# Start-up of the routed-expert loop: gating of the GpSimd limits table, the initial contents of `y`, and the first credit on `bank0_read`

A Trainium2 kernel in raw Bass, reviewed for correctness before it was run.

## The reference

~~~python
import math
import jax, jax.numpy as jnp
from jax import lax
import numpy as np
D_MODEL = 1024
BATCH = 1
SEQ = 256
DEPTH = 2
N_MIXERS = 2
N_DIFF = (DEPTH + 1) // 2
N_RET = DEPTH // 2
DA_HEADS = 8
DA_HEAD_DIM = 64
DA_V_DIM = 2 * DA_HEAD_DIM
Q_BLOCK = 128
RET_HEADS = 4
RET_DK = 256
RET_DV = 512
RET_CHUNK = 128
N_EXPERTS = 64
TOP_K = 8
N_GROUPS = 8
TOPK_GROUPS = 4
EXPERT_FF = 256
SHARED_FF = 256
ROUTED_SCALE = 2.5
DISPATCH_BLOCK = 128
EPS = 1e-6
kernel_name = "hybrid_diffattn_retnet_moe_adaln"
def rmsnorm(x, g):
    xf = x.astype(jnp.float32)
    y = xf * lax.rsqrt(jnp.mean(xf * xf, axis=-1, keepdims=True) + EPS)
    return (y * g.astype(jnp.float32)).astype(x.dtype)
def alibi_slopes(n_heads):
    return 2.0 ** (-8.0 * jnp.arange(1, n_heads + 1, dtype=jnp.float32) / n_heads)
def diff_attention(xn, w_in, w_out, lq1, lk1, lq2, lk2, subln_g, layer_idx):
    B, S, _ = xn.shape
    H, dh, dv = DA_HEADS, DA_HEAD_DIM, DA_V_DIM
    proj = xn @ w_in
    q, k, v = jnp.split(proj, [2 * H * dh, 4 * H * dh], axis=-1)
    q = q.reshape(B, S, 2 * H, dh).transpose(0, 2, 1, 3) * (dh ** -0.5)
    k = k.reshape(B, S, 2 * H, dh).transpose(0, 2, 1, 3)
    v = v.reshape(B, S, H, dv).transpose(0, 2, 1, 3)
    lam_init = 0.8 - 0.6 * math.exp(-0.3 * layer_idx)
    lam = (jnp.exp(jnp.sum(lq1.astype(jnp.float32) * lk1.astype(jnp.float32)))
           - jnp.exp(jnp.sum(lq2.astype(jnp.float32) * lk2.astype(jnp.float32))) + lam_init)
    slopes2 = jnp.repeat(alibi_slopes(H), 2)
    n_blk = S // Q_BLOCK
    q_blocks = q.reshape(B, 2 * H, n_blk, Q_BLOCK, dh).transpose(2, 0, 1, 3, 4)
    kpos = jnp.arange(S)
    def one_block(args):
        qb, b_idx = args
        qpos = b_idx * Q_BLOCK + jnp.arange(Q_BLOCK)
        dist = (qpos[:, None] - kpos[None, :]).astype(jnp.float32)
        s = jnp.einsum('bhqd,bhkd->bhqk', qb, k).astype(jnp.float32) - slopes2[:, None, None] * dist
        s = jnp.where(dist >= 0, s, -jnp.inf)
        p = jax.nn.softmax(s, axis=-1).reshape(B, H, 2, Q_BLOCK, S)
        a = p[:, :, 0] - lam * p[:, :, 1]
        return jnp.einsum('bhqk,bhkv->bhqv', a.astype(v.dtype), v)
    o = lax.map(one_block, (q_blocks, jnp.arange(n_blk)))
    o = o.transpose(1, 0, 3, 2, 4).reshape(B, S, H, dv)
    o = rmsnorm(o, subln_g) * (1.0 - lam_init)
    return o.reshape(B, S, H * dv) @ w_out
def retention(xn, w_in, w_out, gn_g):
    B, S, _ = xn.shape
    H, dk, dv, C = RET_HEADS, RET_DK, RET_DV, RET_CHUNK
    n_c = S // C
    proj = (xn @ w_in).astype(jnp.float32)
    q, k, v, g = jnp.split(proj, [H * dk, 2 * H * dk, 2 * H * dk + H * dv], axis=-1)
    q = q.reshape(B, n_c, C, H, dk).transpose(1, 0, 3, 2, 4)
    k = k.reshape(B, n_c, C, H, dk).transpose(1, 0, 3, 2, 4) * (dk ** -0.5)
    v = v.reshape(B, n_c, C, H, dv).transpose(1, 0, 3, 2, 4)
    log_g = jnp.log1p(-(2.0 ** (-5.0 - jnp.arange(H, dtype=jnp.float32))))
    idx = jnp.arange(C, dtype=jnp.float32)
    diff = idx[:, None] - idx[None, :]
    decay = jnp.where(diff >= 0, jnp.exp(log_g[:, None, None] * jnp.maximum(diff, 0.0)), 0.0)
    zeta = jnp.exp(log_g[:, None] * (C - 1 - idx))
    xi = jnp.exp(log_g[:, None] * (idx + 1))
    g_c = jnp.exp(log_g * C)
    def step(R, inp):
        qc, kc, vc = inp
        inner = jnp.einsum('bhid,bhjd->bhij', qc, kc) * decay
        o = (jnp.einsum('bhij,bhjv->bhiv', inner, vc)
             + jnp.einsum('bhid,bhdv->bhiv', qc, R) * xi[:, :, None])
        R = g_c[:, None, None] * R + jnp.einsum('bhjd,bhjv->bhdv', kc * zeta[:, :, None], vc)
        return R, o
    R0 = jnp.zeros((B, H, dk, dv), jnp.float32)
    _, o = lax.scan(step, R0, (q, k, v))
    o = o.transpose(1, 0, 3, 2, 4).reshape(B, S, H, dv)
    o = rmsnorm(o, gn_g.reshape(H, dv))
    y = jax.nn.silu(g) * o.reshape(B, S, H * dv)
    return y.astype(xn.dtype) @ w_out
def moe(xm, router_w, router_b, w1, w3, w2, s_w1, s_w3, s_w2):
    B, S, D = xm.shape
    T = B * S
    E, K, BLK = N_EXPERTS, TOP_K, DISPATCH_BLOCK
    xt = xm.reshape(T, D)
    scores = jax.nn.sigmoid((xt @ router_w).astype(jnp.float32))
    choice = scores + router_b.astype(jnp.float32)
    grp = choice.reshape(T, N_GROUPS, E // N_GROUPS)
    grp_score = lax.top_k(grp, 2)[0].sum(-1)
    _, grp_idx = lax.top_k(grp_score, TOPK_GROUPS)
    grp_mask = jax.nn.one_hot(grp_idx, N_GROUPS, dtype=jnp.float32).sum(1) > 0
    choice = jnp.where(jnp.repeat(grp_mask, E // N_GROUPS, axis=1), choice, -jnp.inf)
    _, top_idx = lax.top_k(choice, K)
    top_w = jnp.take_along_axis(scores, top_idx, axis=1)
    top_w = top_w / jnp.sum(top_w, axis=-1, keepdims=True) * ROUTED_SCALE
    A = T * K
    flat_e = top_idx.reshape(A).astype(jnp.int32)
    flat_tok = jnp.arange(A, dtype=jnp.int32) // K
    flat_w = top_w.reshape(A)
    order = jnp.argsort(flat_e)
    e_s, tok_s, w_s = flat_e[order], flat_tok[order], flat_w[order]
    counts = jnp.bincount(flat_e, length=E).astype(jnp.int32)
    starts = jnp.cumsum(counts) - counts
    pad_counts = (counts + BLK - 1) // BLK * BLK
    pad_ends = jnp.cumsum(pad_counts)
    pad_starts = pad_ends - pad_counts
    dest = pad_starts[e_s] + jnp.arange(A, dtype=jnp.int32) - starts[e_s]
    n_blocks = -(-A // BLK) + E
    P = n_blocks * BLK
    buf_tok = jnp.full((P,), T, jnp.int32).at[dest].set(tok_s)
    buf_w = jnp.zeros((P,), jnp.float32).at[dest].set(w_s)
    blk_e = jnp.minimum(jnp.searchsorted(pad_ends, jnp.arange(n_blocks, dtype=jnp.int32) * BLK,
                                         side='right'), E - 1)
    x_pad = jnp.concatenate([xt, jnp.zeros((1, D), xt.dtype)], axis=0)
    def blk_step(acc, inp):
        tok, wgt, e = inp
        xb = x_pad[tok]
        h = jax.nn.silu(xb @ w1[e]) * (xb @ w3[e])
        yb = (h @ w2[e]) * wgt[:, None].astype(xb.dtype)
        return acc.at[tok].add(yb), None
    acc0 = jnp.zeros((T + 1, D), xt.dtype)
    acc, _ = lax.scan(blk_step, acc0,
                      (buf_tok.reshape(n_blocks, BLK), buf_w.reshape(n_blocks, BLK), blk_e))
    shared = (jax.nn.silu(xt @ s_w1) * (xt @ s_w3)) @ s_w2
    return (acc[:T] + shared).reshape(B, S, D)
def setup_inputs(seed: int = 0) -> dict:
    key = jax.random.key(seed)
    ks = jax.random.split(key, 25)
    D, F, SF, E = D_MODEL, EXPERT_FF, SHARED_FF, N_EXPERTS
    nrm = lambda k, shape, s: jax.random.normal(k, shape, jnp.float32) * s
    gain = lambda k, shape: 1.0 + 0.02 * jax.random.normal(k, shape, jnp.float32)
    ret_in = 2 * RET_HEADS * RET_DK + 2 * RET_HEADS * RET_DV
    return {
        "x": nrm(ks[0], (BATCH, SEQ, D), 1.0),
        "c": nrm(ks[1], (BATCH, D), 1.0),
        "norm_mix": gain(ks[2], (DEPTH, D)),
        "norm_ffn": gain(ks[3], (DEPTH, D)),
        "ada_w": nrm(ks[4], (DEPTH, D, 6 * D), 0.5 * D ** -0.5),
        "ada_b": nrm(ks[5], (DEPTH, 6 * D), 0.02),
        "da_w_in": nrm(ks[6], (N_DIFF, D, 6 * DA_HEADS * DA_HEAD_DIM), D ** -0.5),
        "da_w_out": nrm(ks[7], (N_DIFF, DA_HEADS * DA_V_DIM, D), (DA_HEADS * DA_V_DIM) ** -0.5),
        "da_lq1": nrm(ks[8], (N_DIFF, DA_HEAD_DIM), 0.1),
        "da_lk1": nrm(ks[9], (N_DIFF, DA_HEAD_DIM), 0.1),
        "da_lq2": nrm(ks[10], (N_DIFF, DA_HEAD_DIM), 0.1),
        "da_lk2": nrm(ks[11], (N_DIFF, DA_HEAD_DIM), 0.1),
        "da_subln": gain(ks[12], (N_DIFF, DA_V_DIM)),
        "ret_w_in": nrm(ks[13], (N_RET, D, ret_in), D ** -0.5),
        "ret_w_out": nrm(ks[14], (N_RET, RET_HEADS * RET_DV, D), (RET_HEADS * RET_DV) ** -0.5),
        "ret_gn": gain(ks[15], (N_RET, RET_HEADS * RET_DV)),
        "router_w": nrm(ks[16], (DEPTH, D, E), D ** -0.5),
        "router_b": nrm(ks[17], (DEPTH, E), 0.01),
        "exp_w1": nrm(ks[18], (DEPTH, E, D, F), D ** -0.5),
        "exp_w3": nrm(ks[19], (DEPTH, E, D, F), D ** -0.5),
        "exp_w2": nrm(ks[20], (DEPTH, E, F, D), F ** -0.5),
        "sh_w1": nrm(ks[21], (DEPTH, D, SF), D ** -0.5),
        "sh_w3": nrm(ks[22], (DEPTH, D, SF), D ** -0.5),
        "sh_w2": nrm(ks[23], (DEPTH, SF, D), SF ** -0.5),
        "final_norm": gain(ks[24], (D,)),
    }
def reference(x, c, norm_mix, norm_ffn, ada_w, ada_b, da_w_in, da_w_out, da_lq1, da_lk1,
              da_lq2, da_lk2, da_subln, ret_w_in, ret_w_out, ret_gn, router_w, router_b,
              exp_w1, exp_w3, exp_w2, sh_w1, sh_w3, sh_w2, final_norm):
    for i in range(DEPTH):
        mod = jax.nn.silu(c) @ ada_w[i] + ada_b[i]
        sh_a, sc_a, g_a, sh_f, sc_f, g_f = jnp.split(mod[:, None, :], 6, axis=-1)
        h = rmsnorm(x, norm_mix[i]) * (1.0 + sc_a) + sh_a
        j = i // N_MIXERS
        if i % N_MIXERS == 0:
            y = diff_attention(h, da_w_in[j], da_w_out[j], da_lq1[j], da_lk1[j],
                               da_lq2[j], da_lk2[j], da_subln[j], i)
        else:
            y = retention(h, ret_w_in[j], ret_w_out[j], ret_gn[j])
        x = x + g_a * y
        h = rmsnorm(x, norm_ffn[i]) * (1.0 + sc_f) + sh_f
        x = x + g_f * moe(h, router_w[i], router_b[i], exp_w1[i], exp_w3[i], exp_w2[i],
                          sh_w1[i], sh_w3[i], sh_w2[i])
    return rmsnorm(x, final_norm)
_drawn_inputs = setup_inputs
def setup_inputs(seed=0):
    import zlib
    import numpy as np
    out = dict(_drawn_inputs(seed))
    spreads = {}
    factors = {'da_lk1': 4.382, 'da_lq2': 4.776, 'ret_gn': 6.727, 'final_norm': 2.847}
    for name, (base, spread) in spreads.items():
        noise = np.random.default_rng([zlib.crc32(name.encode()), seed]).standard_normal(out[name].shape)
        drawn = base * np.exp(spread * noise) if base else spread * noise
        out[name] = __import__('jax').numpy.asarray(drawn.astype(out[name].dtype))
    for name, factor in factors.items():
        out[name] = (out[name] * factor).astype(out[name].dtype)
    return out
~~~

## The kernel before

This version passed the check below.

Parts that the change does not touch are left out, as marked.

~~~python
import math
from contextlib import ExitStack
import concourse.bass as bass
from concourse import mybir
F32 = mybir.dt.float32
BF16 = mybir.dt.bfloat16
F32R = mybir.dt.float32r
I32 = mybir.dt.int32
ALU = mybir.AluOpType
ACT = mybir.ActivationFunctionType
AX_X = mybir.AxisListType.X
P = 128
EPS = 1e-6
RING = 12
TW = 2048
SLOTS = 64
DA_HEADS, DA_DH = 8, 64
RET_HEADS, RET_DK = 4, 256
GROUPS, TOPG, TOPK = 8, 4, 8
ROUTED_SCALE = 2.5
FAR = 1e30
FIRST = 65536.0
LATER = [(1, s) for s in range(4)] + [(0, s) for s in range(2, 6)] + [(1, 4), (1, 5)]
AT_PROJ = [2, 5, 8, 11]
AT_ITEM = [1, 3, 6, 9, 12, 15]
# ... lines 26 to 42 left out
def trunk(nc, x, c, norm_mix, norm_ffn, ada_w, ada_b, da_w_in, da_w_out, da_lq1, da_lk1, da_lq2, da_lk2,
          da_subln, ret_w_in, ret_w_out, ret_gn, router_w, router_b, exp_w1, exp_w3, exp_w2,
          sh_w1, sh_w3, sh_w2, final_norm, out):
    _, T, D = x.shape
    TC, KD = T // P, D // P
    E = router_w.shape[2]
    PAIRS = E // 2
    STEPS = PAIRS // 2
    SHARED_AT = 3
    BIG_RANKS = ((0, 1, 0), (1, 5, 6), (5, 6, 2), (6, 10, 14), (10, 11, 4), (11, STEPS, 22))
    NH = D // 512
    LAM_INIT = 0.8 - 0.6 * math.exp(-0.3 * 0)
    DEPTH = 2
    DA_ITEMS = 2 * DA_HEADS
# ... lines 57 to 60 left out
    with ExitStack() as ctx:
        def sb(name, shape, dt=F32):
            return ctx.enter_context(nc.sbuf_tensor(name, shape, dt))
        def sb2(name, width):
            with nc.sbuf_tensor(name + "_r", [P, width], F32R) as as_f32r:
                pass
            return sb(name, [P, width]), as_f32r
        def sem(name):
            return ctx.enter_context(nc.semaphore(name))
        ring, ring_r = zip(*(sb2(f"ring{i}", 2 * TW) for i in range(RING // 2)))
        X = sb("X", [P, TC, D])
# ... lines 72 to 108 left out
        banks = [ctx.enter_context(nc.psum_tensor(f"bank{i}", [P, 512], F32)) for i in range(8)]
        mod_dram = nc.dram_tensor("mod_dram", [DEPTH, 6, D], F32, kind="Internal").ap()
# ... lines 111 to 147 left out
        S = arena_r[:, 5120:5376]
# ... lines 149 to 151 left out
        ehT = arena[:, 6528:6784].rearrange("p (b n) -> p b n", b=2)
        marks = arena[:, 10210:10212]
        wparts = arena[:, 9760:9952].bitcast(BF16).rearrange("p (e c r) -> p c e r", c=TC, r=3)
        wparts_of = arena[:, 9760:9952].bitcast(BF16)
# ... lines 156 to 218 left out
        scoresT_ready, weights_ready = sem("scoresT_ready"), sem("weights_ready")
        logits_done, scores_ready, chosen_ready, ranks_done, route_ready = (
            sem(n) for n in ("logits_done", "scores_ready", "chosen_ready", "ranks_done", "route_ready"))
        at_rank_ready, experts_placed, limits_ready = (sem(n) for n in ("at_rank_ready", "experts_placed", "limits_ready"))
        sh_gate_up, sh_up, sh_silu, sh_ready, sh_w2_in = (sem(n) for n in ("sh_gate_up", "sh_up", "sh_silu", "sh_ready", "sh_w2_in"))
        U = [{n: sem(f"{n}{l}") for n in (
            "cols_ready", "onehot_ready", "gathered", "xg_lo", "xg_hi", "S_turned", "w_ready", "up_done", "silu_done",
            "eh_ready", "eh_turned", "ehT_ready", "combined", "S_ready", "down0", "down1", "y_hi", "bank0_read",
            "bank1_read", "wsel_ready")}
            for l in range(DEPTH)]
# ... lines 229 to 307 left out
        def _(pool):
# ... lines 309 to 323 left out
            step(nc.gpsimd.memset(upper[:, :], 1.0))
            step(nc.gpsimd.affine_select(out=upper[:, :], in_=upper[:, :], compare_op=ALU.is_gt, fill=0.0, base=0,
                                         pattern=[[1, P]], channel_multiplier=-1))
            nc.gpsimd.memset(ones[:, :], 1.0)
            nc.gpsimd.tensor_copy(ident16[:, :], ident[:, :])
            step(nc.gpsimd.iota(dist[:, :], pattern=[[-1, T]], base=T - P, channel_multiplier=1,
                                allow_small_or_imprecise_dtypes=True))
            step(nc.gpsimd.affine_select(out=dist[:, :], in_=dist[:, :], compare_op=ALU.is_ge, fill=FAR, base=T - P,
                                         pattern=[[-1, T]], channel_multiplier=1))
            nc.gpsimd.iota(slot_no[:, :], pattern=[[1, SLOTS]], base=0, channel_multiplier=0,
                           allow_small_or_imprecise_dtypes=True)
            nc.gpsimd.iota(pass_base[:, 0:4, :], pattern=[[-SLOTS, 4], [0, TC]], base=0, channel_multiplier=0,
                           allow_small_or_imprecise_dtypes=True)
            nc.gpsimd.iota(pass_base[:, 4:12, :], pattern=[[-SLOTS // 2, 8], [0, TC]], base=0, channel_multiplier=0,
                           allow_small_or_imprecise_dtypes=True)
            for first, last, rank0 in BIG_RANKS:
                nc.gpsimd.iota(rank_at[:, first:last, 0:2], pattern=[[2, last - first], [1, 2]], base=rank0, channel_multiplier=0,
                               allow_small_or_imprecise_dtypes=True)
            nc.gpsimd.iota(rank_at[:, :, 2:4], pattern=[[-2, STEPS], [1, 2]], base=E - 2, channel_multiplier=0,
                           allow_small_or_imprecise_dtypes=True)
            nc.gpsimd.iota(expert_id[:, :], pattern=[[0, 2]], base=0, channel_multiplier=1,
                           allow_small_or_imprecise_dtypes=True)
            step(nc.gpsimd.iota(key_row[:, :], pattern=[[-1, E]], base=0, channel_multiplier=0,
                                allow_small_or_imprecise_dtypes=True))
            step(nc.gpsimd.iota(key_col[:, :], pattern=[[0, 1]], base=0, channel_multiplier=-1,
                                allow_small_or_imprecise_dtypes=True))
            for e, key in enumerate((2 * FIRST, FIRST, -FIRST, -2 * FIRST)):
                step(nc.gpsimd.affine_select(out=key_row[:, :], in_=key_row[:, :], compare_op=ALU.not_equal, fill=key, base=-e,
                                             pattern=[[1, E]], channel_multiplier=0))
                step(nc.gpsimd.affine_select(out=key_col[:, :], in_=key_col[:, :], compare_op=ALU.not_equal, fill=key, base=-e,
                                             pattern=[[0, 1]], channel_multiplier=1))
            step(nc.gpsimd.memset(before[:, :, :], 1.0))
            step(nc.gpsimd.affine_select(out=before[:, :, :], in_=before[:, :, :], compare_op=ALU.is_gt, fill=0.0, base=0,
                                         pattern=[[1, GROUPS], [-1, GROUPS]], channel_multiplier=0))
            nc.gpsimd.memset(ret_s[:, :], 0.0).then_inc(pool_consts, 1)
            def store_rows(l, first, at, count):
                pool.wait_ge(rows_ready, at + count)
                for q in range(4):
                    pool.dma_start(mod_dram[l, first:first + count].rearrange("s (q n) -> q s n", q=4)[q:q + 1],
                                   mrow[32 * q:32 * q + 1, at:at + count, :]).then_inc(rows_stored, 16)
            def spread(l, s, done):
                pool.dma_start(gains[:, s, :], mod_dram[l, s:s + 1, :].broadcast_to([P, D])).then_inc(done, 16)
            def turn_mods(l, first):
                pool.dma_start(mod_T[:, l, first:first + 2, :],
                               mod_dram[l, first:first + 2].rearrange("s (p k) -> p s k", k=KD)
                               ).then_inc(mod_T_in[2 * l + first // 3], 16)
            for hd in range(RET_HEADS):
                nc.gpsimd.iota(decay[:, hd, :], pattern=[[1, T]], base=0, channel_multiplier=-1,
                               allow_small_or_imprecise_dtypes=True).then_inc(decay_arg, 1)
            for q in range(4):
                pool.dma_start(browB[32 * q:32 * q + 1, :, :],
                               ada_b[1:2].rearrange("a (s q n) -> q a s n", s=6, q=4)[q]).then_inc(rowsB_in, 16)
                for i, g in enumerate((norm_mix, norm_ffn)):
                    pool.dma_start(nrowB[32 * q:32 * q + 1, i, :], g[1:2, 256 * q:256 * (q + 1)]).then_inc(rowsB_in, 16)
            pool.dma_start(gn[:, :], ret_gn.rearrange("a (c p) -> p (a c)", p=P), allow_slow_non_contiguous=True
                           ).then_inc(late_consts_in, 16)
            for l in range(DEPTH):
                pool.dma_start(rw[:, :, E * l:E * (l + 1)], router_w[l].rearrange("(p k) e -> p k e", k=KD)).then_inc(late_consts_in, 16)
                pool.dma_start(rb[:, l, :], router_b[l:l + 1, :].broadcast_to([P, E])).then_inc(late_consts_in, 16)
            pool.wait_ge(decay_exp, RET_HEADS)
            for hd in range(RET_HEADS):
                ins = nc.gpsimd.affine_select(out=decay[:, hd, :], in_=decay[:, hd, :], compare_op=ALU.is_ge, fill=0.0,
                                              base=0, pattern=[[1, T]], channel_multiplier=-1)
            ins.then_inc(decay_ready, 1)
            pool.wait_ge(proj_done, 12)
            nc.gpsimd.memset(HH[:, 2560:3840], 0.0).then_inc(rows_zero, 1)
            pool.wait_ge(rows_zero, 3)
            for q in range(4):
                pool.dma_start(browA[32 * q:32 * q + 1, :, :],
                               ada_b[0:1].rearrange("a (s q n) -> q a s n", s=6, q=4)[q, :, 2:6]).then_inc(rowsA_in, 16)
                pool.dma_start(nrowA[32 * q:32 * q + 1, 0, :], norm_ffn[0:1, 256 * q:256 * (q + 1)]).then_inc(rowsA_in, 16)
            store_rows(1, 0, 0, 4)
            store_rows(0, 2, 4, 4)
            pool.wait_ge(rows_stored, 128)
            turn_mods(1, 0)
            turn_mods(0, 3)
            spread(0, 2, gates_in)
            spread(0, 5, gates_in)
            store_rows(1, 4, 8, 2)
            pool.wait_ge(rows_stored, 192)
            turn_mods(1, 3)
            pool.wait_ge(x_new, 2)
            spread(1, 2, gate1_in)
            for l in range(DEPTH):
                u = U[l]
                pool.wait_ge(sh_up, l + 1)
                nc.gpsimd.iota(limits[:, :, 0, :], pattern=[[0, STEPS], [SLOTS, 7]], base=SLOTS, channel_multiplier=0,
                               allow_small_or_imprecise_dtypes=True)
                nc.gpsimd.iota(limits[:, :, 1, :], pattern=[[0, STEPS], [SLOTS // 2, 7]], base=SLOTS // 2, channel_multiplier=0,
                               allow_small_or_imprecise_dtypes=True).then_inc(limits_ready, 1)
                nc.gpsimd.memset(y.bitcast(F32), 0.0).then_inc(u["bank0_read"], 1)
                if l == 1:
                    pool.wait_ge(x_new, 6)
                    pool.dma_start(gains[:, 2, :], final_norm.rearrange("(a d) -> a d", a=1).broadcast_to([P, D])
                                   ).then_inc(last_gain, 16)
                pool.wait_ge(route_ready, l + 1)
                unit = pool.alloc_register(f"pool_unit{l}")
                pool.reg_mov(unit, 0)
                with pool.Fori(0, STEPS) as it:
                    for kind in range(2):
                        n = pool.value_load(npass[0:1, bass.ds(it * 2 + kind, 1)], min_val=1, max_val=(4, 8)[kind])
                        pair = [pool.value_load(expert_at[0:1, bass.ds(it * 4 + 2 * kind + j, 1)], min_val=0, max_val=E - 1)
                                for j in range(2)]
                        with pool.Fori(0, n) as i:
                            g = pool.snap(unit, min_val=0, max_val=254)
                            pool.wait_ge(u["S_turned"], g + 1)
                            for j in range(2):
                                ins = nc.gpsimd.tensor_tensor(
                                    rk[:, TC * j:TC * j + TC], rank.rearrange("p e c -> p (e c)")[:, bass.ds(pair[j] * TC, TC)],
                                    pass_base.rearrange("p a b -> p (a b)")[:, bass.ds(i * TC + 4 * TC * kind, TC)], ALU.add)
                            ins.then_inc(u["cols_ready"], 1)
                            pool.wait_ge(u["cols_ready"], g + 1)
                            pool.reg_add(unit, unit, 1)
                            for j in range(2):
                                for tc in range(TC):
                                    m = TC * j + tc
                                    if kind == 0:
                                        ins = nc.gpsimd.tensor_scalar(Pg[:, tc, SLOTS * j:SLOTS * (j + 1)], slot_no[:, :],
                                                                      rk[:, m:m + 1], None, ALU.is_equal)
                                    else:
                                        ins = nc.gpsimd.tensor_scalar(
                                            Pg[:, tc, :].rearrange("p (b j s) -> p j b s", b=2, j=2)[:, j],
                                            slot_no[:, 0:SLOTS // 2].unsqueeze(1).to_broadcast([P, 2, SLOTS // 2]),
                                            rk[:, m:m + 1], None, ALU.is_equal)
                            ins.then_inc(u["onehot_ready"], 1)
                            pool.wait_ge(weights_ready, l + 1)
                            for j in range(2):
                                ins = nc.gpsimd.tensor_copy(wsel_of[:, 6 * j:6 * j + 6], wparts_of[:, bass.ds(pair[j] * 6, 6)])
                            ins.then_inc(u["wsel_ready"], 1)
                if l == 0:
                    pool.wait_ge(out_done, 12)
                    spread(1, 5, gates_in)
        @block.scalar
        def _(act):
            act.dma_start(cT[:, :], c.rearrange("o (p k) -> p (o k)", k=KD)).then_inc(c_in, 16)
            act.dma_start(X[:, :, :], x[0].rearrange("(c p) d -> p c d", p=P)).then_inc(x_in, 16)
            for i, v in enumerate((da_lq1, da_lk1, da_lq2, da_lk2)):
                act.dma_start(lvec[:, i, :], v.broadcast_to([P, DA_DH])).then_inc(consts_in, 16)
            act.dma_start(subg[:, :], da_subln.rearrange("a p -> p a"), allow_slow_non_contiguous=True).then_inc(consts_in, 16)
            act.wait_ge(c_in, 16)
            nc.scalar.activation(cs[:, :], cT[:, :], ACT.Silu).then_inc(c_silu, 1)
            def release(k):
                act.sem_inc(tiles_used, k)
            norms = [0]
            def load_root_table():
                nc.scalar.activation(lexp[:, 0:1], ident[:, 0:1], ACT.Sqrt)
            def norm_stats():
                n = norms[0]
                if n in (2, 4):
                    load_root_table()
                for tc in range(TC):
                    if n == 0:
                        act.wait_ge(x_in, 16)
                    else:
                        act.wait_ge(x_new, TC * (n - 1) + tc + 1)
                    nc.scalar.activation(h[:, tc, :], X[:, tc, :], ACT.Square, accum_out=ss[:, tc:tc + 1]
                                         ).then_inc(sumsq, 1)
                act.wait_ge(meansq, n + 1)
                nc.scalar.activation(rs[:, 0:TC], ss[:, 0:TC], ACT.Sqrt).then_inc(root, 1)
                norms[0] += 1
            def evict_hT():
                n = norms[0] - 1
                act.wait_ge(mod_T_in[n], 1 if n == 0 else 16)
                for m in (0, 2):
                    act.wait_ge(h_turned, 4 * n + m + 1)
                    for kk in range(2):
                        k = 2 * m + kk
                        ins = nc.scalar.activation(hT_full[:, k, :], banks[m][:, T * kk:T * kk + T], ACT.Identity,
                                                   scale=mod_T[:, n // 2, 3 * (n % 2) + 1, k:k + 1],
                                                   bias=mod_T[:, n // 2, 3 * (n % 2), k:k + 1])
                    ins.then_inc(hT_act, 1)
                for m in range(4):
                    if m % 2 == 0:
                        act.wait_ge(hT_act, 2 * n + m // 2 + 1)
                    else:
                        act.wait_ge(hT_dve, 2 * n + m // 2 + 1)
# ... lines 500 to 529 left out
            def moe(l):
# ... lines 531 to 539 left out
                for tc in range(TC):
                    act.wait_ge(rest_ready, TC * l + tc + 1)
                    nc.scalar.copy(parts[:, tc, 1, :], h[:, tc, :]).then_inc(part_mid, 1)
                act.wait_ge(sh_up, l + 1)
                nc.scalar.activation(sg, banks[0][:, :], ACT.Silu).then_inc(sh_silu, 1)
                release(2)
# ... lines 546 to 549 left out
                with act.Fori(0, STEPS) as it:
                    for kind in range(2):
                        n = act.value_load(npass[0:1, bass.ds(it * 2 + kind, 1)], min_val=1, max_val=(4, 8)[kind])
                        F = (256, P)[kind]
# ... lines 554 to 574 left out
            def evict_aT(n):
                act.wait_ge(a_turned, n + 1)
                W = P * (1 + n % 2)
# ... lines 578 to 600 left out
            for n in range(2 * DA_HEADS):
                W = P * (1 + n % 2)
# ... lines 603 to 673 left out
        def _(pe):
# ... lines 675 to 739 left out
            def moe(l):
# ... lines 741 to 747 left out
                for i in range(2):
# ... lines 749 to 756 left out
                    if i == 1:
                        pe.wait_ge(chosen_ready, l + 1)
                        nc.tensor.matmul(banks[3][:, 0:E], upper[:, :], mb[:, 0, :], start=True, stop=True)
                        nc.tensor.matmul(banks[3][:, E:2 * E], ones[:, :], mb[:, 0, :], start=True, stop=False)
# ... lines 761 to 777 left out
                    if i == 0:
                        ins.then_inc(sh_gate_up, 1)
                ins.then_inc(sh_up, 1)
                def shared_down():
                    pe.wait_ge(sh_w2_in, 16 * (l + 1))
# ... lines 783 to 796 left out
                pe.wait_ge(u["S_ready"], 1)
                pe.wait_ge(u["bank0_read"], 1)
                for bank in banks[4:8]:
                    nc.tensor.matmul(bank[:, :], S[:, 0:P], y[:, 0, 0:512], start=True, stop=False, skip_group_check=True)
# ... lines 801 to 805 left out
                def steps_of(it):
                    for kind in range(2):
# ... lines 808 to 811 left out
                        W = P // len(lanes)
# ... lines 813 to 815 left out
                        with pe.Fori(0, n):
                            g = pe.snap(unit, min_val=0, max_val=254)
                            pe.wait_ge(u["onehot_ready"], g + 1)
                            for half in range(2):
                                if half == 1:
                                    pe.wait_ge(u["bank0_read"], g + 1)
                                for kk in range(4):
                                    for tc in range(TC):
# ... lines 824 to 884 left out
                pe.wait_ge(u["S_ready"], total + 1)
                pe.wait_ge(u["bank0_read"], total + 1)
                pe.wait_ge(u["bank1_read"], total + 1)
                combine(0, last=True).then_inc(routed_done, 1)
# ... lines 889 to 997 left out
        def _(dve):
# ... lines 999 to 1022 left out
                    dve.wait_ge(h_turned, 4 * n + m + 1)
                    for kk in range(2):
                        k = 2 * m + kk
                        ins = nc.vector.tensor_scalar(hT_full[:, k, :], banks[m][:, T * kk:T * kk + T],
                                                      mod_T[:, n // 2, 3 * (n % 2) + 1, k:k + 1],
                                                      mod_T[:, n // 2, 3 * (n % 2), k:k + 1], ALU.mult, ALU.add)
                    ins.then_inc(hT_dve, 1)
                for m in range(4):
                    dve.wait_ge(hT_rounded, 4 * n + m + 1)
                    nc.vector.tensor_tensor(hT_lo[:, 2 * m:2 * m + 2, :], hT_full[:, 2 * m:2 * m + 2, :],
                                            hT_hi[:, 2 * m:2 * m + 2, :], ALU.subtract).then_inc(hT_split, 1)
            def low_part(*key):
                dve.wait_ge(w_hi, split.index(key) + 1)
                nc.vector.tensor_tensor(slot_r(where[key]), slot(where[key]),
                                        high[key[0:2]][key[2] % 2], ALU.subtract).then_inc(w_lo, 1)
            def update_x(gate, done):
                for tc in range(TC):
                    dve.wait_ge(*done[tc])
                    for hf in range(NH):
                        ins = nc.vector.tensor_tensor(h[:, tc, 512 * hf:512 * hf + 512], banks[4 + NH * tc + hf][:, :],
                                                      gains[:, gate, 512 * hf:512 * hf + 512], ALU.mult)
                    step(ins)
                    ins = nc.vector.tensor_tensor(X[:, tc, :], X[:, tc, :], h[:, tc, :], ALU.add).then_inc(x_new, 1)
            def moe(l):
                norm_root()
                dve.wait_ge(rw_rounded, l + 1)
                nc.vector.tensor_tensor(rw_lo, rw[:, :, :], rw_hi, ALU.subtract).then_inc(rw_split, 1)
                evict_hT()
                low_part("shared", l, 0)
                low_part("shared", l, 1)
                def rest_part(tc):
                    nc.vector.tensor_tensor(h[:, tc, :], h[:, tc, :], parts[:, tc, 0, :], ALU.subtract).then_inc(rest_ready, 1)
                def low_rest_part(tc):
                    dve.wait_ge(part_mid, TC * l + tc + 1)
                    return nc.vector.tensor_tensor(parts[:, tc, 2, :], h[:, tc, :], parts[:, tc, 1, :], ALU.subtract)
                dve.wait_ge(h_turned, 4 * norms[0])
                dve.wait_ge(part_hi, l + 1)
                rest_part(0)
                dve.wait_ge(scores_ready, l + 1)
                dve.wait_ge(late_consts_in, 16 * 5)
                step(nc.vector.tensor_copy(score, banks[2][:, T:2 * T].rearrange("p (c l e) -> p c l e", c=TC, l=DEPTH)[:, :, l, :]))
                step(nc.vector.tensor_tensor(choice, score, rb[:, l:l + 1, :].to_broadcast([P, TC, E]), ALU.add))
                for tc in range(TC):
                    for gr in range(GROUPS):
                        ins = nc.vector.max(top[:, tc * GROUPS + gr, :], choice[:, tc, 8 * gr:8 * gr + 8])
                step(ins)
                step(nc.vector.tensor_tensor(gs.rearrange("p c g -> p (c g)").unsqueeze(2), top[:, :, 0:1], top[:, :, 1:2], ALU.add))
                other = gs.unsqueeze(2).to_broadcast([P, TC, GROUPS, GROUPS])
                own = gs.unsqueeze(3).to_broadcast([P, TC, GROUPS, GROUPS])
                nc.vector.tensor_tensor(cmp1, other, own, ALU.is_gt)
                step(nc.vector.tensor_tensor(cmp2, other, own, ALU.is_equal))
                for tc in range(TC):
                    ins = nc.vector.tensor_tensor(cmp2[:, tc, :, :], cmp2[:, tc, :, :], before[:, :, :], ALU.mult)
                step(ins)
                step(nc.vector.tensor_tensor(cmp1, cmp1, cmp2, ALU.add))
                step(nc.vector.tensor_reduce(grank, cmp1, AX_X, ALU.add))
                step(nc.vector.tensor_scalar(grank, grank, TOPG - 0.5, -FAR, ALU.is_gt, ALU.mult))
                step(nc.vector.tensor_tensor(masked.rearrange("p c (g m) -> p (c g) m", m=8),
                                             choice.rearrange("p c (g m) -> p (c g) m", m=8),
                                             grank.rearrange("p c g -> p (c g)").unsqueeze(2).to_broadcast([P, TC * GROUPS, 8]),
                                             ALU.add))
                for tc in range(TC):
                    ins = nc.vector.max(top8[:, tc, :], masked[:, tc, :])
                step(ins)
                for tc in range(TC):
                    ins = nc.vector.match_replace(chosen[:, tc, :], top8[:, tc, :], masked[:, tc, :], -3e38)
                step(ins)
                step(nc.vector.tensor_tensor(chosen, chosen, masked, ALU.not_equal))
                nc.vector.tensor_copy(mb, chosen).then_inc(chosen_ready, 1)
                dve.wait_ge(ranks_done, l + 1)
                nc.vector.scalar_tensor_tensor(out=choice, in0=banks[3][:, 0:TC * E].rearrange("p (c e) -> p c e", c=TC),
                                               scalar=1.0, in1=chosen, op0=ALU.add, op1=ALU.mult)
                nc.vector.scalar_tensor_tensor(out=key_own, in0=banks[3][0:E, 3 * E:3 * E + 1], scalar=float(E), in1=key_col[:, :],
                                               op0=ALU.mult, op1=ALU.add)
                nc.vector.tensor_copy(count_own[:, 0:1], banks[3][0:E, 3 * E:3 * E + 1])
                step(nc.vector.scalar_tensor_tensor(out=keys, in0=banks[3][0:E, 2 * E:3 * E], scalar=float(E), in1=key_row[:, :],
                                                    op0=ALU.mult, op1=ALU.add))
                step(nc.vector.tensor_scalar(above, keys, key_own, None, ALU.is_gt))
                step(nc.vector.tensor_reduce(rank_own, above, AX_X, ALU.add))
                nc.vector.tensor_scalar(at_rank, rank_at.rearrange("e i m -> e (i m)"), rank_own, None, ALU.is_equal
                                        ).then_inc(at_rank_ready, 1)
                nc.vector.tensor_scalar(rank.rearrange("p e c -> p c e"), choice, -1.0, None, ALU.add)
                u = U[l]
                nc.vector.memset(S.bitcast(F32), 0.0).then_inc(u["S_ready"], 1)
                nc.vector.memset(w_slot, 0.0).then_inc(u["S_turned"], 1)
                nc.vector.memset(marks, 0.0).then_inc(u["bank1_read"], 1)
                step(nc.vector.tensor_tensor(masked, score, chosen, ALU.mult))
                step(nc.vector.tensor_reduce(wsum, masked, AX_X, ALU.add))
                step(nc.vector.reciprocal(winv, wsum))
                for tc in range(TC):
                    ins = nc.vector.tensor_scalar(weight[:, tc, :], masked[:, tc, :], winv[:, tc:tc + 1], ROUTED_SCALE,
                                                  ALU.mult, ALU.mult)
                step(ins)
                dve.wait_ge(experts_placed, l + 1)
                nc.vector.tensor_copy(expert_at, banks[3][0:1, 4 * E:5 * E])
                step(nc.vector.tensor_copy(count_at, banks[3][0:1, 5 * E:6 * E]))
                pairs = count_at.rearrange("a (q j) -> a j q", j=2)
                step(nc.vector.tensor_tensor(cmax, pairs[:, 0, :], pairs[:, 1, :], ALU.max))
                dve.wait_ge(limits_ready, l + 1)
                step(nc.vector.tensor_tensor(over, cmax.unsqueeze(2).to_broadcast([1, PAIRS, 7]), limits_row, ALU.is_gt))
                step(nc.vector.tensor_reduce(npf, over, AX_X, ALU.add))
                nc.vector.tensor_scalar(npass, npf, 1.0, None, ALU.add).then_inc(route_ready, 1)
                rest_part(1)
                low_rest_part(0)
                dve.wait_ge(sh_silu, l + 1)
                nc.vector.tensor_tensor(shT, sg.rearrange("p (b t) -> p b t", b=2),
                                        banks[1][:, :].rearrange("p (b t) -> p b t", b=2), ALU.mult).then_inc(sh_ready, 1)
                low_rest_part(1).then_inc(parts_ready, 1)
                step(nc.vector.tensor_copy(wparts[:, :, :, 0], weight))
                step(nc.vector.tensor_tensor(wrest, weight, wparts[:, :, :, 0], ALU.subtract))
                step(nc.vector.tensor_copy(wparts[:, :, :, 1], wrest))
                nc.vector.tensor_tensor(wparts[:, :, :, 2], wrest, wparts[:, :, :, 1], ALU.subtract).then_inc(weights_ready, 1)
                dve.wait_ge(route_ready, l + 1)
                unit = dve.alloc_register(f"dve_unit{l}")
                dve.reg_mov(unit, 0)
                with dve.Fori(0, STEPS) as it:
                    for kind in range(2):
                        n = dve.value_load(npass[0:1, bass.ds(it * 2 + kind, 1)], min_val=1, max_val=(4, 8)[kind])
                        F, W = (256, P)[kind], (SLOTS, SLOTS // 2)[kind]
                        with dve.Fori(0, n):
                            g = dve.snap(unit, min_val=0, max_val=254)
                            dve.wait_ge(u["gathered"], g * 2 + 2)
                            for k in range(4, KD):
                                to, got = xg[:, k, :], banks[0][:, P * (k - 4):P * (k - 4) + P]
                                if kind == 1:
                                    to = to.rearrange("p (b n) -> p b n", b=2)
                                    got = banks[0][:, P * (k - 4):P * (k - 4) + SLOTS].unsqueeze(1).to_broadcast([P, 2, SLOTS])
                                ins = nc.vector.tensor_scalar(to, got, mod_T[:, l, 4, k:k + 1], mod_T[:, l, 3, k:k + 1],
                                                              ALU.mult, ALU.add)
                                if k % 2:
                                    ins.then_inc(u["xg_hi"], 1)
                            dve.wait_ge(u["S_turned"], g + 2)
                            for i in range(P // W):
                                j = i % 2
                                ins = nc.vector.tensor_reduce(w_slot[W * i:W * i + W, :], banks[3][W * i:W * i + W, T + 3 * j:T + 3 * j + 3],
                                                              AX_X, ALU.add)
                            ins.then_inc(u["w_ready"], 1)
                            dve.wait_ge(u["w_ready"], g + 1)
                            dve.wait_ge(u["silu_done"], g + 1)
                            if kind == 0:
                                ins = nc.vector.scalar_tensor_tensor(out=eh.rearrange("p b n -> p n b"),
                                                                     in0=banks[1][:, F:2 * F].rearrange("p (n b) -> p n b", b=2),
                                                                     scalar=w_slot, in1=sg[:, 0:F].rearrange("p (n b) -> p n b", b=2),
                                                                     op0=ALU.mult, op1=ALU.mult)
                            else:
                                ins = nc.vector.scalar_tensor_tensor(out=eh[:, 0, :], in0=banks[1][:, F:2 * F], scalar=w_slot,
                                                                     in1=sg[:, 0:F], op0=ALU.mult, op1=ALU.mult)
                            ins.then_inc(u["eh_ready"], 1)
                            dve.wait_ge(u["combined"], g + 1)
                            nc.vector.tensor_copy(S, banks[3][:, 0:T]).then_inc(u["S_ready"], 1)
                            for hf in range(NH):
                                dve.wait_ge(u["y_hi"], g * 2 + hf + 1)
                                nc.vector.tensor_tensor(y[:, 1, 512 * hf:512 * hf + 512], banks[hf][:, :],
                                                        y[:, 0, 512 * hf:512 * hf + 512], ALU.subtract
                                                        ).then_inc(u[f"bank{hf}_read"], 1)
                            dve.reg_add(unit, unit, 1)
                dve.wait_ge(gates_in, (32, 48)[l])
                update_x(5, ((routed_done, 2 * l + 1), (routed_done, 2 * l + 2)))
            norm_root()
            dve.wait_ge(consts_in, 16 * 5)
            step(nc.vector.tensor_tensor(lprod, lvec[:, 0:4:2, :], lvec[:, 1:4:2, :], ALU.mult))
            nc.vector.tensor_reduce(lsum[:, :], lprod, AX_X, ALU.add).then_inc(lam_sums, 1)
            nc.vector.tensor_scalar(subs[:, :], subg[:, :], 1.0 - LAM_INIT, None, ALU.mult)
            dve.wait_ge(lam_exp, 1)
            step(nc.vector.tensor_tensor(nlam[:, :], lexp[:, 1:2], lexp[:, 0:1], ALU.subtract))
            step(nc.vector.tensor_scalar(nlam[:, :], nlam[:, :], -LAM_INIT, None, ALU.add))
            dve.wait_ge(rows0_in, 16 * 8)
            dve.wait_ge(ada_done, 2)
            step(nc.vector.tensor_tensor(mrow0[:, 1, :], banks[4][:, 256:512], brow0[:, 1, :], ALU.add))
            nc.vector.scalar_tensor_tensor(out=mrow0[:, 1, :], in0=mrow0[:, 1, :], scalar=1.0, in1=nrow0[:, 0, :],
                                           op0=ALU.add, op1=ALU.mult).then_inc(row0_ready, 1)
# ... lines 1194 to 1220 left out
            def finish_a(n):
                W = P * (1 + n % 2)
# ... lines 1223 to 1233 left out
            for n in range(DA_ITEMS):
                hd, qb = n // 2, n % 2
                W = P * (1 + qb)
# ... lines 1237 to 1322 left out
_INS = ["x", "c", "norm_mix", "norm_ffn", "ada_w", "ada_b", "da_w_in", "da_w_out", "da_lq1", "da_lk1", "da_lq2",
        "da_lk2", "da_subln", "ret_w_in", "ret_w_out", "ret_gn", "router_w", "router_b", "exp_w1", "exp_w3",
        "exp_w2", "sh_w1", "sh_w3", "sh_w2", "final_norm"]
_OUTS = [((1, 256, 1024), "float32")]
def kernel(**inputs):
# ... lines 1328 to 1333 left out
    for name in _INS:
        a = _np.ascontiguousarray(inputs[name])
        arrays[f"in_{name}_dram"] = a
        args.append(nc.dram_tensor(f"in_{name}_dram", a.shape, _mybir.dt.from_np(a.dtype), kind="ExternalInput").ap())
    for i, (shape, dtype) in enumerate(_OUTS):
        dt = _mybir.dt.from_np(_np.dtype(dtype))
        args.append(nc.dram_tensor(f"out_{i}_dram", shape, dt, kind="ExternalOutput").ap())
# ... lines 1341 to 1345 left out
~~~

## The change

The change takes a full-width GpSimd clear of `y` out of the path between routing and the first expert pass of each layer. `S` is still zeroed, so the opening matmuls and the empty first combine contribute zero whatever finite values `y` holds. The first `bank0_read` credit now comes from a tiny VectorE memset beside the one for `bank1_read`. With no clear of `y` left to hold back, GpSimd builds the pass-limit table as soon as the experts are chosen, instead of after the shared up projection.

~~~diff
--- before.py
+++ after.py
@@ -405,14 +405,13 @@
             pool.wait_ge(x_new, 2)
             spread(1, 2, gate1_in)
             for l in range(DEPTH):
                 u = U[l]
-                pool.wait_ge(sh_up, l + 1)
+                pool.wait_ge(chosen_ready, l + 1)
                 nc.gpsimd.iota(limits[:, :, 0, :], pattern=[[0, STEPS], [SLOTS, 7]], base=SLOTS, channel_multiplier=0,
                                allow_small_or_imprecise_dtypes=True)
                 nc.gpsimd.iota(limits[:, :, 1, :], pattern=[[0, STEPS], [SLOTS // 2, 7]], base=SLOTS // 2, channel_multiplier=0,
                                allow_small_or_imprecise_dtypes=True).then_inc(limits_ready, 1)
-                nc.gpsimd.memset(y.bitcast(F32), 0.0).then_inc(u["bank0_read"], 1)
                 if l == 1:
                     pool.wait_ge(x_new, 6)
                     pool.dma_start(gains[:, 2, :], final_norm.rearrange("(a d) -> a d", a=1).broadcast_to([P, D])
                                    ).then_inc(last_gain, 16)
@@ -1104,8 +1103,9 @@
                 nc.vector.tensor_scalar(rank.rearrange("p e c -> p c e"), choice, -1.0, None, ALU.add)
                 u = U[l]
                 nc.vector.memset(S.bitcast(F32), 0.0).then_inc(u["S_ready"], 1)
                 nc.vector.memset(w_slot, 0.0).then_inc(u["S_turned"], 1)
+                nc.vector.memset(marks, 0.0).then_inc(u["bank0_read"], 1)
                 nc.vector.memset(marks, 0.0).then_inc(u["bank1_read"], 1)
                 step(nc.vector.tensor_tensor(masked, score, chosen, ALU.mult))
                 step(nc.vector.tensor_reduce(wsum, masked, AX_X, ALU.add))
                 step(nc.vector.reciprocal(winv, wsum))
~~~

## The check

The check is the build for the chip, then a run in the instruction-level simulator with its race detector on. The run must end, and the outputs must be finite and agree with the reference within bounds. The ways it can end:

A. it passes
B. a data race: two accesses to the same memory (SBUF, PSUM or DRAM) that nothing orders, a PSUM bank conflict among them
C. a semaphore race: a wait that different increments can meet, or an increment or clear that is not ordered with a wait and can change what the wait sees
D. deadlock or hang: instructions wait on each other for ever, whether the build finds the cycle, the simulator stops, or the run times out
E. NaN or inf turns up in an output or on the way
F. wrong values: finite, but they differ from the reference by more than the check allows
G. a read of memory that was never written or still holds another tile's data, or an access out of bounds
H. the build refuses the kernel: no space, an operand or instruction that the hardware rules do not allow, or a check of the builder such as low-precision accumulation
I. the chip stops the program with an error

## The review, before the run

**Contents of `y` (NaN risk).** Two places read `y` before any pass fills it. One is the initialisation `nc.tensor.matmul(bank[:, :], S[:, 0:P], y[:, 0, 0:512], start=True, ...)`. The other is the combine in trip 0, since VectorE waits for `combined >= g + 1` before writing the first real `S`. Zero times finite is zero, but zero times NaN is NaN, so every byte of `y` must already have been written with finite data.

The definition of `y` is not shown. The old gate `pool.wait_ge(sh_up, l + 1)` suggests that its memory is read by the shared projections. `y` spans 2·1024 = 2048 columns, and each of `hT_hi` and `hT_lo` spans KD·T = 8·256 = 2048. `S` starts at column 5120 and is cleared before `sh_up`, so `S` cannot overlap a live shared operand. A layout with `y` on one split of `hT`, just below `S`, fits all of this. The leftover is then a finite float32r tile rewritten in both layers. PE has already consumed it, so its new read needs no new wait.

**Later writes of `y`.** ScalarE's and VectorE's writes of `y` still follow the PE `down` and `combined` events. They did not depend on the removed memset.

**`bank0_read` counts.** Before, there was one GpSimd credit plus one VectorE credit per unit. Now all credits come from VectorE, still 1 + total. PE needs 1 at the start, g + 1 in trip g, and total + 1 at the end. The semaphore is separate for each layer, so the counts close.

**Bank 0 itself.** The early credit does not say that ScalarE has finished reading the shared gate from bank 0, but the old GpSimd credit did not either. `parts_ready` follows the `sh_silu` wait and the product into `shT`. The gather needs `parts`, so it should be behind that.

**Deadlock.** The new credit precedes `dve.wait_ge(experts_placed, l + 1)`. It sits between the `S_turned` and `bank1_read` credits. `ranks_done`, which VectorE needs first, is issued in the shared loop before the PE start-up wait. No cycle appears.

**GpSimd ordering lost with `sh_up`.** `limits` is now ordered only after `chosen_ready`. `rk` and `Pg` are ordered after `route_ready` and `S_turned`. `wsel` is still behind `weights_ready`, which follows `sh_silu`.

`limits` or `Pg` would race if it overlapped an `hT` split still being read. `S` at 5120, `ehT` at 6528 and a 1152-column gap that fits `xg` plus `Pg` suggest these sit on dead `hT_full`. That tile is finished before the scores. The hidden arena map leaves this only inferred. For layer 1, the VectorE reads of `limits` in layer 0 come long before the second `chosen_ready`.

**`marks`: least trusted place.** Two adjacent instructions both run `nc.vector.memset(marks, 0.0)` with no `step` between them. This is a same-engine write after write of identical zeros, and nothing reads `marks`. The Trainium skill's page "VectorE: DVE Perf Modes" calls VectorE strictly in order but says a same-engine read after write still needs a semaphore. Here there is no read and the writes go down one queue. A detector that demands completion for every overlapping pair would report it. The two columns `10210:10212` could have been split between the memsets, so this is the main chance of a race report.

**PSUM and numerics.** The initial matmul still uses `start=True` over each whole bank. The Trainium skill's PSUM page says such a matmul clears the written-bits of its zero region and overwrites. Stale sums are therefore removed, and a zero `S` adds nothing. Shapes and dtypes are unchanged.

Chances: A 0.60, B 0.25, C 0.02, D 0.01, E 0.05, F 0.02, G 0.03, H 0.01, I 0.01.

Forecast: A

## The result

The version failed with a data race.

~~~text
RaceCondition: Single-core race (core 0)
WRITE(arena) without proper synchronization with prior op WRITE(arena) which is DVE instruction #268, but this WRITE is only synchronized with DVE instructions through #263.
Prior Instruction I-7040 : DVE Memset out=[dt.float32@arena_set+10210:[[12288, 128], [1, 2]]] mode=Const constant=0  update:S[bank0_read0]++1
Current Instruction I-7041 : DVE Memset out=[dt.float32@arena_set+10210:[[12288, 128], [1, 2]]] mode=Const constant=0  update:S[bank1_read0]++1
~~~

## The repair

A later version passed the same check. Against the failing version:

~~~diff
--- before.py
+++ after.py
@@ -1098,20 +1098,20 @@
                                                     op0=ALU.mult, op1=ALU.add))
                 step(nc.vector.tensor_scalar(above, keys, key_own, None, ALU.is_gt))
                 step(nc.vector.tensor_reduce(rank_own, above, AX_X, ALU.add))
                 nc.vector.tensor_scalar(at_rank, rank_at.rearrange("e i m -> e (i m)"), rank_own, None, ALU.is_equal
                                         ).then_inc(at_rank_ready, 1)
                 nc.vector.tensor_scalar(rank.rearrange("p e c -> p c e"), choice, -1.0, None, ALU.add)
                 u = U[l]
                 nc.vector.memset(S.bitcast(F32), 0.0).then_inc(u["S_ready"], 1)
                 nc.vector.memset(w_slot, 0.0).then_inc(u["S_turned"], 1)
-                nc.vector.memset(marks, 0.0).then_inc(u["bank0_read"], 1)
-                nc.vector.memset(marks, 0.0).then_inc(u["bank1_read"], 1)
+                nc.vector.memset(marks[:, 0:1], 0.0).then_inc(u["bank0_read"], 1)
+                nc.vector.memset(marks[:, 1:2], 0.0).then_inc(u["bank1_read"], 1)
                 step(nc.vector.tensor_tensor(masked, score, chosen, ALU.mult))
                 step(nc.vector.tensor_reduce(wsum, masked, AX_X, ALU.add))
                 step(nc.vector.reciprocal(winv, wsum))
                 for tc in range(TC):
                     ins = nc.vector.tensor_scalar(weight[:, tc, :], masked[:, tc, :], winv[:, tc:tc + 1], ROUTED_SCALE,
                                                   ALU.mult, ALU.mult)
                 step(ins)
                 dve.wait_ge(experts_placed, l + 1)
                 nc.vector.tensor_copy(expert_at, banks[3][0:1, 4 * E:5 * E])
~~~

## Why

The fault is one pair of lines that the change makes adjacent:

`nc.vector.memset(marks, 0.0).then_inc(u["bank0_read"], 1)`
`nc.vector.memset(marks, 0.0).then_inc(u["bank1_read"], 1)`

Both write all of `marks`, defined as `arena[:, 10210:10212]`. The report shows the same output for both instructions: start 10210, 128 partitions, two columns. Before the change the `bank1_read` line was the only printed line that wrote `marks`, once per layer, so there was no overlapping neighbour.

Nothing makes the second write wait for the first to complete. The first memset raises `bank0_read`, and the code between the two lines waits on nothing. Both instructions sit in one VectorE queue, but the detector did not count queue order as completion for these two writes.

The numbers in the message can be counted out. The last wrapped instruction before the pair is `step(nc.vector.tensor_reduce(rank_own, above, AX_X, ALU.add))`. Five VectorE instructions follow it:

- the compare into `at_rank`
- the subtraction into `rank`
- the memset of `S`
- the memset of `w_slot`
- the first memset of `marks`

If `step` waits for its instruction and the reduction is #263, these five are #264 to #268. That agrees with "DVE instruction #268" and "only synchronized with DVE instructions through #263". The definition of `step` is not printed, so this is a match rather than a proof. The semaphore names `bank0_read0` and `bank1_read0` place the report in layer 0, since the names are built as `f"{n}{l}"`.

The repair gives each memset its own column: `marks[:, 0:1]` carries the `bank0_read` credit and `marks[:, 1:2]` the `bank1_read` credit. Within a layer the two writes no longer share a byte, so they need no order. Across layers, column 0 and column 1 are each written again in layer 1, after many wrapped VectorE instructions.

This removes the unordered overlap itself and does not merely hide it from the detector. The overlap was harmless to the values, though: both writes put 0.0, and no printed line reads `marks`. In the printed lines the tile serves only to carry two semaphore increments. Wrapping the first memset in an ordered wait should also satisfy the detector, at the cost of a stall on VectorE (not run).

The rest of the change had nothing to do with the failure. The repair keeps the earlier gate `pool.wait_ge(chosen_ready, l + 1)` and the removal of the `y` memset, and that version passed. So whatever `y` holds at the start did not bring NaN into the run, the earlier `limits` raised no race, and the credits of `bank0_read` closed.

The evidence does not settle which earlier tile supplies the leftover bytes of `y`, because the arena map is not printed. The definition of `y` is not needed to explain this result.

## On a chip

Probably only the checker objects: both memsets write 0.0 to the same bytes and no printed line reads `marks`, so either order of landing gives the same memory, and each semaphore still gets its increment. This rests on the code; the Trainium skill's page "VectorE: DVE Perf Modes" reports stale same-engine reads without a semaphore but measures no write after write, and nothing was run on a chip.

## The review in hindsight

The review found the exact pair, gave B a chance of 0.25 and called it the least trusted place, yet forecast A. The step that went wrong is the weight put on "Here there is no read and the writes go down one queue." That sentence is true, but the forecast took identical values and queue order as enough, without checking whether the detector grants completion order inside one engine. The review's next sentence says that a detector demanding completion "would report it", and nothing in the code closed that suspicion.

The code gave a hint. Where printed VectorE instructions run back to back without `step`, they write separate tiles or separate slices, such as `top[:, tc * GROUPS + gr, :]`, `top8[:, tc, :]`, `chosen[:, tc, :]`. Where `cmp2` is rewritten by the next instructions, the earlier write is wrapped in `step`. The new pair breaks that habit, although `marks` has two columns, one for each memset.

A smaller flaw: the review credits the page "VectorE: DVE Perf Modes" with strict order. That page describes a pipeline drain and says it is not a data-visibility fence, which weakens the argument.

The conclusions on counts, deadlock and finite contents of `y` agree with the repaired version's pass; the guess about where `y` lies stays unconfirmed.

## What to carry to other kernels

When an instruction is duplicated to carry a second semaphore increment, check its destination as well as its semaphore. In this run the race detector reported two overlapping VectorE writes with no wait between them, although they write the same constant and no printed line reads it. Give each such marker write its own bytes, as the repair does with one column each.
